# A change to a kernel

A Trainium2 kernel in raw Bass. Each change is traced through the code before it is run; then its result is given, and at the end why.

## The inputs

From the reference program:

~~~python
D_MODEL = 1024
BATCH = 1
SEQ = 1024
DEPTH = 1
GRID_W = 64
CTX_LEN = 256
HEAD_DIM = 64
A_HEADS = 8
A_KV_HEADS = 2
A_WINDOW = 128
A_BLOCK = 128
B_HEADS = 8
NA_MAX_KH = 8
NA_KW = 16
NA_ROW_BLOCK = 2
A_WIDTH = A_HEADS * HEAD_DIM
A_KV_WIDTH = A_KV_HEADS * HEAD_DIM
B_WIDTH = B_HEADS * HEAD_DIM
MIX_WIDTH = A_WIDTH + B_WIDTH
IN_COLS = A_WIDTH + 2 * A_KV_WIDTH + 3 * B_WIDTH
FFN_HIDDEN = -(-8 * D_MODEL // (3 * 256)) * 256
N_MOD = 6
ROPE_BASE = 10000.0
EPS = 1e-6
CHUNK = 64
N_MIXERS = 4
GLA_HEADS = 4
GLA_DK = (D_MODEL // 2) // GLA_HEADS
GLA_DV = D_MODEL // GLA_HEADS
GLA_GATE_RANK = 16
GLA_TAU = 16.0
GLA_IN = 2 * GLA_HEADS * GLA_DK + 2 * GLA_HEADS * GLA_DV + GLA_GATE_RANK
POOL_WINDOWS = (2, 4, 8, 16)
POOL_GROUPS = len(POOL_WINDOWS)
POOL_GW = D_MODEL // POOL_GROUPS
SSD_DINNER = 2 * D_MODEL
SSD_HEADDIM = 64
SSD_HEADS = SSD_DINNER // SSD_HEADDIM
SSD_GROUPS = 4
SSD_HPG = SSD_HEADS // SSD_GROUPS
SSD_STATE = 128
SSD_CONV = 4
SB_HEADS = 16
def setup_inputs(seed=0):
    out = dict(first_inputs(seed))
    for name, value in second_inputs(seed + 1).items():
        if name != "x":
            out[name + "_2"] = value
    return out
def setup_inputs(seed=0):
    import zlib
    import numpy as np
    out = dict(_drawn_inputs(seed))
    spreads = {}
    factors = {'norm1_g': 3.813,
     'qn_a': 8.0,
     'kn_a': 8.0,
     'sink_a': 8.0,
     'qn_b': 8.0,
     'kn_b': 8.0,
     'rpb_b': 8.0,
     'on_a': 3.027,
     'on_b': 3.03,
     'ffn_norm_w_2': 4.519,
     'final_norm_w_2': 2.851,
     'gla_norm_w_2': 5.305,
     'ffn_conv_b_2': 4.504}
    for name, (base, spread) in spreads.items():
        noise = np.random.default_rng([zlib.crc32(name.encode()), seed]).standard_normal(out[name].shape)
        drawn = base * np.exp(spread * noise) if base else spread * noise
        out[name] = __import__('jax').numpy.asarray(drawn.astype(out[name].dtype))
    for name, factor in factors.items():
        out[name] = (out[name] * factor).astype(out[name].dtype)
    return out
~~~

## The kernel

This version passes the check below. Parts that the changes do not touch are left out, as marked.

~~~python
from contextlib import ExitStack
import numpy as np
import concourse.bass as bass
from concourse import mybir
F = mybir.dt.float32
R = mybir.dt.float32r
BF = mybir.dt.bfloat16
ALU = mybir.AluOpType
ACT = mybir.ActivationFunctionType
AX = mybir.AxisListType.X
KB = 1024
BIG = 1.0e30
# ... lines 13 to 21 left out
DNG = [5, 5, 4, 4, 4]
NH = 22
def slab_plan():
    plan = [("mod", m) for m in range(16)]
# ... lines 26 to 30 left out
        for kind, a in order:
# ... lines 32 to 36 left out
    plan += ffn("f1", "d1")
    plan += [("gl", 0)] + [("gk", m) for m in range(4)] + [("gv", m) for m in range(8)]
    plan += [("gq", m) for m in range(4)] + [("gr", m) for m in range(8)]
    plan += [("go", m) for m in range(8)]
    plan += ffn("f2", "d2")
    return plan
def ffn_order():
    order, done, start = [], 0, 0
    for g, n in enumerate(DNG):
        while done < min(start + n + 1, NH):
            order.append(("gu", done))
            done += 1
        order.append(("dn", g))
        start += n
    return order
def activation(*a, **k):
    return lambda e: e.activation(*a, **k)
def matmul(*a, **k):
    return lambda e: e.matmul(*a, **k)
def memset(*a, **k):
    return lambda e: e.memset(*a, **k)
def reciprocal(*a, **k):
    return lambda e: e.reciprocal(*a, **k)
def scalar_tensor_tensor(*a, **k):
    return lambda e: e.scalar_tensor_tensor(*a, **k)
def tensor_copy(*a, **k):
    return lambda e: e.tensor_copy(*a, **k)
def tensor_reduce(*a, **k):
    return lambda e: e.tensor_reduce(*a, **k)
def tensor_scalar(*a, **k):
    return lambda e: e.tensor_scalar(*a, **k)
def tensor_tensor(*a, **k):
    return lambda e: e.tensor_tensor(*a, **k)
def tensor_tensor_reduce(*a, **k):
    return lambda e: e.tensor_tensor_reduce(*a, **k)
def transpose(*a, **k):
    return lambda e: e.transpose(*a, **k)
def build(nc, T, out):
    B0 = 16512
    names = {}
    def at(name, off, shape, dt):
        return nc.alloc_sbuf_tensor_at(name, shape, dt, offset=off)
    o = B0
    cst = at("cst", o, [128, C_N], F); o += C_N * 4
    vec = at("vec", o, [128, V_N], F); o += V_N * 4
    mv = at("mv", o, [128, M_N], F); o += M_N * 4
    idb = at("idb", o, [128, 128], BF); o += 256
    mlb = at("mlb", o, [128, 128], BF); o += 256
    mrb = at("mrb", o, [128, 128], BF); o += 256
    snk = at("snk", o, [128, 16], F); o += 64
    csl = at("csl", o, [128, 16], F); o += 64
    nmx = at("nmx", o, [128, 32], F); o += 128
    den = at("den", o, [128, 32], F); o += 128
    rdn = at("rdn", o, [128, 32], F); o += 128
# ... lines 91 to 98 stand in the diff
    AH = o
    hh = at("hh", o, [128, 8, 1024], R); o += 32 * KB
    hl = at("hl", o, [128, 8, 1024], R); o += 32 * KB
    U = o
    with ExitStack() as ctx:
        sem = lambda n: ctx.enter_context(nc.semaphore(n))
        S = [ctx.enter_context(nc.psum_tensor(f"S{i}", [128, 1024], F)) for i in range(3)]
        M = [ctx.enter_context(nc.psum_tensor(f"M{i}", [128, 512], F)) for i in range(2)]
        class Queue:
            def __init__(self, name):
                self.name, self.sem, self.n, self.items, self.seen = name, sem("s_" + name), 0, [], {}
            def wait(self, *toks):
                for s, v in toks:
                    if self.seen.get(s.name, 0) < v:
                        self.seen[s.name] = v
                        self.items.append(lambda e, s=s, v=v: e.wait_ge(s, v))
            def run(self, f, *toks):
                self.wait(*toks)
                self.items.append(f)
            def op(self, f, *toks):
                self.wait(*toks)
                self.n += 1
                self.items.append(lambda e: f(e).then_inc(self.sem, 1))
                return (self.sem, self.n)
        pe, act, dve, pool, sp = (Queue(n) for n in ("pe", "act", "dve", "pool", "sp"))
        def load(s, n, dst, src, *toks):
            sp.run(lambda e: e.dma_start(dst, src).then_inc(s, 16), *toks)
            return (s, 16 * n)
        class Ring:
            def __init__(self, n):
                self.n, self.i, self.readers = n, 0, [()] * n
            def take(self):
                k = self.i % self.n
                self.i += 1
                return k, self.readers[k]
        slots = Ring(3)
        mslot = Ring(2)
        plan = slab_plan()
        s_raw = [sem(f"s_raw{i}") for i in range(3)]
# ... lines 138 to 144 stand in the diff
            if kind == "mod":
                return T["w_mod0"][m], 1024
            if kind in ("d1", "d2"):
                g = m // 8
                k0, k = sum(DNG[:g]), DNG[g]
                return T["w_" + kind][m % 8][:, 128 * k0:128 * (k0 + k)], 128 * k
# ... lines 151 to 162 stand in the diff
                return
            cur["split"] += 1
# ... lines 165 to 171 stand in the diff
            r = raw[:, j, 0:n]
            a = act.op(activation(h, r, ACT.Copy), loaded[i], *free)
            b = pool.op(tensor_tensor(l, r, h.bitcast(F), ALU.subtract), a, loaded[i], *free)
# ... lines 175 to 186 stand in the diff
            k_, w_i, wt = next_slab(kind)
            j, free = slots.take()
            pe.wait(*wt)
            pe.wait(*free)
            if ctx_act is not None:
                jc, cfree = mslot.take()
                pe.wait(*cfree)
            for k in range(kt):
                pe.wait(*toks[k])
                wk, vk = wh[:, k_, k, 0:mm], wl[:, k_, k, 0:mm]
                for n, (w, x) in enumerate(((wk, hi), (wk, lo), (vk, hi))):
                    st, en = k == 0 and n == 0, k == kt - 1 and n == 2
                    for c in range(0, width, 512):
                        last = (matmul(
                            S[j][0:mm, c:c + 512], w, x[:, k, c:c + 512], start=st, stop=en))
                        if en and c == width - 512 and ctx_act is None:
                            tok = pe.op(last)
                        else:
                            pe.run(last)
                    if ctx_act is not None:
                        cx = ctx_act[0] if n != 1 else ctx_act[1]
                        f = (matmul(
                            M[jc][0:mm, 0:256], w, cx[:, k, :], start=st, stop=en))
                        if en:
                            tok = pe.op(f)
                        else:
                            pe.run(f)
            w_free[w_i] = (tok,)
            if ctx_act is not None:
                return j, jc, tok
            return j, tok
# ... lines 218 to 225 stand in the diff
        hcl = at("hcl", U + 8 * KB, [128, 8, 256], R)
        P_QB, P_KA, P_KB, P_V = U, U + 16 * KB, U + 21 * KB, U + 41 * KB
        P_QA, P_CS = U + 66 * KB, U + 82 * KB
        P_SQ, P_RS, P_RP, P_VT = U + 90 * KB, U + 95 * KB, U + 100 * KB, U + 100 * KB
        qb = at("qb", P_QB, [128, 4, 1024], F)
        ka = at("ka", P_KA, [128, 1280], F)
        kb = at("kb", P_KB, [128, 4, 1280], F)
        vv = at("vv", P_V, [128, 10, 640], F)
        qa = at("qa", P_QA, [128, 4, 1024], F)
        cs = at("cs", P_CS, [128, 2, 1024], F)
        sq = at("sq", P_SQ, [128, 1280], F)
        rs = at("rs", P_RS, [128, 1280], F)
        rp = at("rp", P_RP, [128, 1024], F)
        vt = at("vt", P_VT, [128, 1280], F)
        xw = at("xw", P_V, [128, 8, 1280], F)
        xq = at("xq", P_KA, [128, 3, 1280], F)
        s_xw = [sem(f"s_xw{i}") for i in range(8)]
        t_xw = []
        for k in range(8):
            t_xw.append(load(s_xw[k], 1, xw[:, k, :], T["xT"][k]))
            if k in (1, 3, 5):
                load_slab()
        t_cs = load(sem("s_cs"), 1, cs[:, :, :], T["cs"])
        t_sil = act.op(activation(csl[:, :], csl[:, :], ACT.Silu), t_c)
# ... lines 250 to 259 stand in the diff
        for k in range(8):
            a, free = xqr.take()
            t = act.op(activation(xq[:, a, :], xw[:, k, :], ACT.Square), t_xw[k], *free)
            pe.wait(t, t_c)
            for c, d in ((0, S[j][:, 0:512]), (512, S[j][:, 512:1024]), (1024, M[jc][:, 0:256])):
                f = (matmul(
                    d, cst[:, C_ONE:C_ONE + 128], xq[:, a, c:c + min(512, 1280 - c)], start=k == 0, stop=k == 7))
                if c == 1024:
                    t_ms = pe.op(f)
                else:
                    pe.run(f)
            xqr.readers[a] = (t_ms,)
        act.op(activation(rs[:, 0:1024], S[j][:, :], ACT.Ln, bias=EPS), t_ms)
        t = act.op(activation(rs[:, 1024:1280], M[jc][:, 0:256], ACT.Ln, bias=EPS))
        slots.readers[j] = mslot.readers[jc] = (t,)
        t_rs = act.op(activation(rs[:, :], rs[:, :], ACT.Exp, scale=-0.5), t)
        t_xr = []
        for k in range(8):
            eng = pool if k % 2 else dve
            t_xr.append(eng.op(tensor_tensor(xw[:, k, :], xw[:, k, :], rs[:, :], ALU.mult), t_rs, t_xw[k]))
        jm, mfree = mslot.take()
        pe.wait(t_sil, *mfree)
        for m in range(16):
            while cur["split"] <= m:
                split_slab()
            for k in range(8):
                f = (matmul(
                    M[jm][:, 2 * m:2 * m + 2], raw[:, m % 3, 128 * k:128 * k + 128], csl[:, 2 * k:2 * k + 2],
                    start=k == 0, stop=k == 7))
                pe.wait(loaded[m])
                if k == 7:
                    t = pe.op(f)
                else:
                    pe.run(f)
            raw_free[m] = (t,)
            load_slab()
        at_slab["i"] = 16
        mp = M[jm][:, 0:32].rearrange("p (m c) -> p c m", c=2)
        t1 = dve.op(tensor_tensor(mv[:, M_MOD:M_MOD + 16], mp[:, 0, :], vec[:, V_BMOD:V_BMOD + 16], ALU.add), t)
        t2 = dve.op(tensor_tensor(mv[:, M_CMOD:M_CMOD + 16], mp[:, 1, :], vec[:, V_BMOD:V_BMOD + 16], ALU.add))
        mslot.readers[jm] = (t1, t2)
        t1 = dve.op(scalar_tensor_tensor(mv[:, M_G1:M_G1 + 8], mv[:, M_MOD + 8:M_MOD + 16], 1.0,
                                                     vec[:, V_N1:V_N1 + 8], ALU.add, ALU.mult), t2)
        t_g = dve.op(scalar_tensor_tensor(mv[:, M_GC:M_GC + 8], mv[:, M_CMOD + 8:M_CMOD + 16], 1.0,
                                                      vec[:, V_N1:V_N1 + 8], ALU.add, ALU.mult), t1)
        t_h = []
        for k in range(8):
            xk = xw[:, k, :]
            ta = act.op(activation(xk[:, 0:1024], xk[:, 0:1024], ACT.Identity,
                        bias=mv[:, M_MOD + k:M_MOD + k + 1], scale=mv[:, M_G1 + k:M_G1 + k + 1]), t_g, t_xr[k])
            tb = act.op(activation(xk[:, 1024:1280], xk[:, 1024:1280], ACT.Identity,
                        bias=mv[:, M_CMOD + k:M_CMOD + k + 1], scale=mv[:, M_GC + k:M_GC + k + 1]))
            dve.op(tensor_copy(hh[:, k, :], xk[:, 0:1024]), tb)
            tc_ = dve.op(tensor_copy(hch[:, k, :], xk[:, 1024:1280]))
            td = pool.op(tensor_tensor(hl[:, k, :], xk[:, 0:1024], hh[:, k, :].bitcast(F), ALU.subtract), tc_, tb)
            te = dve.op(tensor_tensor(hcl[:, k, :], xk[:, 1024:1280], hch[:, k, :].bitcast(F), ALU.subtract), tc_)
            t_h.append((te, td))
        units = [("k", ka[:, :], vec[:, V_KA:V_KA + 1], True)]
# ... lines 318 to 321 left out
        t_ready = {}
        free_sq, free_vt, free_rp = [()], [()], [()]
        st = {}
        def stage0(u):
            kind, dst, g, rope = units[u]
# ... lines 327 to 333 left out
            if kind == "v":
                d = (sq if dst % 2 else vt)[:, :]
                dve.wait(*free_vt[0], *free_rp[0], *free_sq[0])
# ... lines 337 to 346 left out
        def stage1(u):
            kind, dst, g, rope = units[u]
            j, free = slots.take()
            cx = kind != "q"
            if cx:
                jc, cfree = mslot.take()
                pe.wait(*cfree)
            pe.wait(*free)
            if kind == "v":
                pe.wait(st[u])
                src = sq if dst % 2 else vt
                for i in range(10):
                    d = S[j][:, 128 * i:128 * i + 128] if i < 8 else M[jc][:, 128 * (i - 8):128 * (i - 7)]
                    f = transpose(d, src[:, 128 * i:128 * i + 128], ID)
                    if i == 9:
                        t = pe.op(f)
                    else:
                        pe.run(f)
                if dst % 2:
                    free_sq[0] = (t,)
                else:
                    free_vt[0] = (t,)
                c = 128 * dst
                act.op(activation(vv[:, 0:8, c:c + 128], S[j][:, :].rearrange("p (a b) -> p a b", b=128), ACT.Copy), t)
                tt = act.op(activation(vv[:, 8:10, c:c + 128], M[jc][:, 0:256].rearrange("p (a b) -> p a b", b=128), ACT.Copy))
                slots.readers[j] = mslot.readers[jc] = (tt,)
                t_ready[u] = (tt,)
                return
            w = 1280 if cx else 1024
            t = act.op(activation(sq[:, 0:w], dst[:, 0:w], ACT.Square), st[u], *free_sq[0])
            pe.wait(t)
            blk = cst[:, C_BLK:C_BLK + 128]
            pe.run(matmul(S[j][:, 0:512], blk, sq[:, 0:512], start=True, stop=True))
            f = matmul(S[j][:, 512:1024], blk, sq[:, 512:1024], start=True, stop=True)
            if cx:
                pe.run(f)
                t = pe.op(matmul(M[jc][:, 0:256], blk, sq[:, 1024:1280], start=True, stop=True))
            else:
                t = pe.op(f)
            free_sq[0] = (t,)
            w = 1280 if cx else 1024
            tt = act.op(activation(rs[:, 0:1024], S[j][:, :], ACT.Ln, bias=EPS), t, *st.get("rs_free", ()))
            slots.readers[j] = (tt,)
            if cx:
                tt = act.op(activation(rs[:, 1024:1280], M[jc][:, 0:256], ACT.Ln, bias=EPS))
                mslot.readers[jc] = (tt,)
            tt = act.op(activation(rs[:, 0:w], rs[:, 0:w], ACT.Exp, scale=-0.5), tt)
            tt = dve.op(scalar_tensor_tensor(dst[:, 0:w], dst[:, 0:w], g, rs[:, 0:w], ALU.mult, ALU.mult), tt, t_qg, st[u])
            st["rs_free"] = (tt,)
            st[u, "n"] = tt
            t_ready[u] = (tt,)
        def stage2(u):
            kind, dst, g, rope = units[u]
            if not rope:
                return
            j, free = slots.take()
            pe.wait(st[u, "n"], *free)
            pm = cst[:, C_PERM:C_PERM + 128]
            pe.run(matmul(S[j][:, 0:512], pm, dst[:, 0:512], start=True, stop=True))
            t = pe.op(matmul(S[j][:, 512:1024], pm, dst[:, 512:1024], start=True, stop=True))
            ta = dve.op(tensor_tensor(rp[:, :], S[j][:, :], cs[:, 1, :], ALU.mult), t, t_cs, *free_rp[0], *free_vt[0])
            slots.readers[j] = (ta,)
            tb = pool.op(tensor_tensor(dst[:, 0:1024], dst[:, 0:1024], cs[:, 0, :], ALU.mult), t, t_cs, st[u, "n"])
            tb = pool.op(tensor_tensor(dst[:, 0:1024], dst[:, 0:1024], rp[:, :], ALU.add), ta, tb)
            free_rp[0] = (tb,)
            t_ready[u] = (tb,)
        nu = len(units)
        for s in range(nu + 2):
            if s < nu:
                stage0(s)
            if 1 <= s <= nu:
# ... lines 418 to 614 stand in the diff
                       vec[:, V_N2:V_N2 + 8], ALU.add, ALU.mult), t)
        xt = at("xt", U, [128, 8, 1024], F)
        x2 = at("x2", U + 32 * KB, [128, 1024], F)
        sqt = at("sqt", U + 36 * KB, [128, 2, 1024], F)
        rs2 = at("rs2", U + 44 * KB, [128, 1024], F)
        tt_ = at("tt_", U + 48 * KB, [128, 3, 1024], F)
        s_xt = [sem(f"s_xt{i}") for i in range(8)]
        att_done = (it["b", "o"], (pe.sem, pe.n))
# ... lines 623 to 629 stand in the diff
                t = act.op(activation(osq[:, :], buf[:, b, :], ACT.Square,
                           accum_out=oss[:, c:c + 1]), it["ab"[n], "o"], *att_done, (act.sem, act.n))
        t = act.op(activation(ors[:, :], oss[:, :], ACT.Ln, bias=EPS, scale=1.0 / 512), t)
        t_or = act.op(activation(ors[:, :], ors[:, :], ACT.Exp, scale=-0.5), t)
        t_on = []
        for n, buf in enumerate((oa, ob)):
            for b in range(8):
                eng = dve if b % 2 else pool
                t_on.append(eng.op(tensor_scalar(buf[:, b, :], buf[:, b, :],
                            ors[:, 8 * n + b:8 * n + b + 1], None, ALU.mult), t_or))
        t_h = [[] for _ in range(8)]
        for n, buf in enumerate((oa, ob)):
            for f_ in range(4):
                j, free = slots.take()
                pe.wait(*free)
                for b in range(8):
                    pe.wait(t_on[8 * n + b])
                    f = transpose(S[j][:, 128 * b:128 * b + 128],
                                                                        buf[:, b, 128 * f_:128 * f_ + 128], ID)
                    if b == 7:
                        t = pe.op(f)
                    else:
                        pe.run(f)
                k = 4 * n + f_
                g = vec[:, V_ONA + k:V_ONA + k + 1]
                ta = act.op(activation(hh[:, k, :], S[j][:, :], ACT.Copy, scale=g), t, *att_done)
                tb = dve.op(scalar_tensor_tensor(hl[:, k, :], S[j][:, :], g,
                            hh[:, k, :].bitcast(F), ALU.mult, ALU.subtract), ta, *att_done)
                slots.readers[j] = (ta, tb)
                t_h[k] = (ta, tb)
        sqr = Ring(2)
        x2s = {"tok": (), "free": ()}
        def square(k, tok, X):
            a, free = sqr.take()
            t = act.op(activation(sqt[:, a, :], X[:, k, :], ACT.Square), *tok, *free, *x2s.get("ovl", ()))
            if k == 0:
                t = pool.op(tensor_copy(x2[:, :], sqt[:, a, :]), t, *x2s["free"])
            else:
                t = pool.op(tensor_tensor(x2[:, :], x2[:, :], sqt[:, a, :], ALU.add), t, *x2s["tok"])
            sqr.readers[a] = (t,)
            x2s["tok"] = (t,)
        def rstd():
            j, free = slots.take()
            pe.wait(*free, *x2s["tok"])
            one = cst[:, C_ONE:C_ONE + 128]
            pe.run(matmul(S[j][:, 0:512], one, x2[:, 0:512], start=True, stop=True))
            t = pe.op(matmul(S[j][:, 512:1024], one, x2[:, 512:1024], start=True, stop=True))
            x2s["free"] = (t,)
            t = act.op(activation(rs2[:, :], S[j][:, :], ACT.Ln, bias=EPS), t)
            slots.readers[j] = (t,)
            return act.op(activation(rs2[:, :], rs2[:, :], ACT.Exp, scale=-0.5), t)
        ttr = Ring(3)
        def normed(G, SH, toks):
            t_rs = rstd()
            out_ = []
            for k in range(8):
# ... lines 686 to 694 left out
                ta = dve.op(tensor_copy(hh[:, k, :], y), t)
                tb = dve.op(tensor_tensor(hl[:, k, :], y, hh[:, k, :].bitcast(F), ALU.subtract), ta)
# ... lines 697 to 708 left out
        sqr.readers = [(t_or,)] * 2
# ... lines 710 to 718 left out
        def emit_hidden(j_, y, ty, r, ring_k):
            q = j_ % 6
            ta = dve.op(tensor_copy(fh[:, q, :], y), ty, *hid_free.get(j_ - 6, ()))
            tb = pool.op(tensor_tensor(fl[:, q, :], y, fh[:, q, :].bitcast(F), ALU.subtract), ty, ta)
            hid[j_] = (ta, tb)
            return tb
        def down(kind, g, gate, final):
            k0, n = sum(DNG[:g]), DNG[g]
            for m in range(8):
                k_, w_i, wt = next_slab(kind)
                j, free = slots.take()
                pe.wait(*wt, *free)
                for k in range(n):
                    q = (k0 + k) % 6
                    pe.wait(*hid[k0 + k])
# ... lines 734 to 749 left out
        sgr.readers = prr.readers = None
        sgr.readers, prr.readers = [t_h[-1]] * 2, [t_h[-1]] * 2
        x2s["ovl"] = ()
        for kind, a in ffn_order():
            if kind == "gu":
                jg, tg = gemm("f1g", 8, 128, hh, hl, t_h)
                s_, free = sgr.take()
                p_, pfree = prr.take()
# ... lines 758 to 763 left out
                tb = emit_hidden(a, pr[:, p_, :], t, None, None)
# ... lines 765 to 767 left out
        ttr.readers = [prr.readers[0] + prr.readers[1] + sgr.readers[0] + sgr.readers[1]] * 3
        s_sp = sem("s_spill")
        for k in range(8):
            t_sp = load(s_sp, k + 1, T["spill"][k], xt[:, k, :], *t_xt[k])
        act.wait(*ttr.readers[0])
# ... lines 773 to 785 left out
        t_w2 = load(sem("s_w2"), 1, wg2[0:17, :], T["w_gate2"], *ffn_done)
# ... lines 787 to 789 left out
        slots.readers[j] = (t_glr,)
        jg, free = mslot.take()
# ... lines 792 to 796 left out
        dring.readers = [dfree, dfree]
        jz, zfree = slots.take()
        zring = Ring(2)
        zring.readers = [zfree, zfree]
        pe.wait(*free)
        for i in range(8):
            z, zf = zring.take()
            Z = S[jz][:, 512 * z:512 * z + 512]
# ... lines 805 to 807 left out
            ta = act.op(activation(ge[:, a, :], Z, ACT.Abs), t, *gf, *ffn_done)
            ta = act.op(activation(ge[:, a, :], ge[:, a, :], ACT.Exp, scale=-1.0), ta)
            ta = act.op(activation(ge[:, a, :], ge[:, a, :], ACT.Ln, bias=1.0), ta)
            tb = dve.op(scalar_tensor_tensor(gz[:, a, :], Z, 0.0, ge[:, a, :], ALU.min, ALU.subtract),
# ... lines 812 to 828 left out
        mslot.readers[jg] = (t_ege,)
        slots.readers[jd] = dring.readers[0] + dring.readers[1]
        slots.readers[jz] = zring.readers[0] + zring.readers[1]
# ... lines 832 to 834 left out
        def g_fin(u):
            kind, m, a, t = u
            j, free = slots.take()
            pe.wait(t, *free)
# ... lines 839 to 874 left out
        kvr.readers = [slots.readers[2], slots.readers[2], mslot.readers[0], mslot.readers[1]]
# ... lines 876 to 882 left out
        def kv(h, c):
            b, free = kvr.take()
            pe.wait(*free, t_kd[h], t_v[2 * h], t_v[2 * h + 1])
            p0, i = 64 * (c % 2), c // 2
# ... lines 887 to 898 left out
        def oo(h, c, s, t):
            pe.wait(t, t_q[h], *o_rd[0], *o_rd[1])
# ... lines 901 to 909 left out
        def head_out(h, t):
            O = vo[:, h, :, :].rearrange("p a b -> p (a b)")
            ta = act.op(activation(O[:, 0:1024], S[0][:, :], ACT.Copy), t)
            tb = dve.op(tensor_copy(O[:, 1024:2048], S[1][:, :]), t)
# ... lines 914 to 929 left out
        slots.readers = [o_rd[0], o_rd[1], kvr.readers[0] + kvr.readers[1]]
        mslot.readers = [kvr.readers[2], kvr.readers[3]]
        def head_norm(h):
            O = vo[:, h, :, :].rearrange("p a b -> p (a b)")
            j, free = slots.take()
            pe.wait(*free)
            for d in range(2):
                t = act.op(activation(gsq[:, :], O[:, 1024 * d:1024 * d + 1024], ACT.Square),
                           *t_gn[h], *free_gsq[0], *ffn_done)
                pe.wait(t)
# ... lines 940 to 968 left out
        r_done = (pe.sem, pe.n)
        t_h = []
        for m in range(8):
            Od, t = t_o[m]
            ta = dve.op(tensor_copy(hh[:, m, :], Od), t, r_done)
            tb = pool.op(tensor_tensor(hl[:, m, :], Od, hh[:, m, :].bitcast(F), ALU.subtract), t, ta, r_done)
# ... lines 975 to 983 left out
        ttr.readers = [t_h[-1]] * 3
# ... lines 985 to 990 left out
        sqr.readers = [x2s["tok"]]
        t_z = [dve.op(memset(ub[:, i, 0:2], 0.0), *t, *x2s["tok"]) for i in range(2)]
        ubr = Ring(2)
        ubr.readers = [(t_z[1],), (t_z[1],)]
# ... lines 995 to 1008 left out
        for kind, a in ffn_order():
            if kind == "gu":
# ... lines 1011 to 1017 left out
                tb = emit_hidden(a, tv_[:, 0, :], t, None, None)
# ... lines 1019 to 1023 left out
        j, free = slots.take()
        pe.wait(*free, *x2s["tok"])
# ... lines 1026 to 1030 left out
        s_out = sem("s_out")
        for k in range(8):
            ta = dve.op(scalar_tensor_tensor(fo[:, k, :], xt[:, k, :], vec[:, V_FIN + k:V_FIN + k + 1],
                        rs3[:, :], ALU.mult, ALU.mult), t, *t_xt[k])
            t_out = load(s_out, k + 1, out[k], fo[:, k, :], ta)
        sp.wait(t_out)
# ... lines 1037 to 1039 left out
        def _(e):
# ... lines 1041 to 1043 left out
        def _(e):
# ... lines 1045 to 1047 left out
        def _(e):
# ... lines 1049 to 1051 left out
        def _(e):
# ... lines 1053 to 1055 left out
        def _(e):
# ... lines 1057 to 1080 left out
def bias_index():
    dr = np.zeros((128, 23, 64), int)
    dc = np.zeros((128, 23, 64), int)
    ok = np.zeros((128, 23, 64), bool)
    q = np.arange(128)
    qr, qc = q // 64, q % 64
    kc = np.arange(64)
    c0 = np.clip(qc - 8, 0, 48)
# ... lines 1089 to 1105 left out
def layout(i):
# ... lines 1107 to 1126 left out
    cc = np.stack([cols(i["c"][0]), cols(i["c_ctx"])], 2)
# ... lines 1128 to 1136 left out
    qa, ka, va, qb, kb, vb = np.split(w, np.cumsum([512, 128, 128, 512, 512]), axis=1)
# ... lines 1138 to 1143 left out
    dr, dc, ok = bias_index()
    A["bias"] = np.where(ok[None], i["rpb_b"][0][:, dr, dc], f(-BIG)).astype(f)
    g = i["gla_w_in_2"][0]
    q, k, vv, r, gl = np.split(g, np.cumsum([512, 512, 1024, 1024]), axis=1)
# ... lines 1148 to 1157 left out
def kernel(**inputs):
# ... lines 1159 to 1162 left out
    T = {}
    for name, a in arrays.items():
        T[name] = nc.dram_tensor(f"in_{name}", a.shape, mybir.dt.from_np(a.dtype), kind="ExternalInput").ap()
    T["spill"] = nc.dram_tensor("spill", (8, 128, 1024), F).ap()
# ... lines 1167 to 1171 left out
~~~

## The check

Each version is built for the chip and then run in the instruction-level simulator with its race detector on. The run must end, and the outputs must be finite and agree with the reference within bounds. A version can fail by a data race, a semaphore race, a deadlock, NaN or inf, wrong values, a read of memory that it has not written, or a refusal by the build. The simulator fills memory that was never written with NaN and refuses most reads of bytes that still belong to an earlier tile.

## Change 1, to the kernel above

~~~diff
--- before.py
+++ after.py
@@ -91,8 +91,9 @@
     oss = at("oss", o, [128, 16], F); o += 64
     ors = at("ors", o, [128, 16], F); o += 64
     ege = at("ege", o, [128, 4, 16], F); o += 256
-    one1 = at("one1", o, [128, 128], F); o += 512
+    dsn = at("dsn", o, [128, 32], F); o += 128
     o = (o + 31) // 32 * 32
+    A_RAW, A_W = o, o + 12 * KB
     raw = at("raw", o, [128, 3, 1024], F); o += 12 * KB
     wh = at("wh", o, [128, 2, 8, 128], R); o += 8 * KB
     wl = at("wl", o, [128, 2, 8, 128], R); o += 8 * KB
@@ -138,7 +139,7 @@
         raw_free, w_free = {}, {}
         loaded, split = {}, {}
         cur = {"load": 0, "split": 0, "w": 0}
-        extra = []
+        raw_gate, w_gate = [], []
         def src_of(kind, m):
             if kind == "raw":
                 return T["w_modT"][m], 1024
@@ -151,12 +152,12 @@
             return T["w_" + kind][m], 1024
         def load_slab():
             i = cur["load"]
-            if i >= len(plan):
+            if i >= (len(plan) if raw_gate else 34):
                 return
             cur["load"] += 1
             src, n = src_of(*plan[i])
             j = i % 3
-            loaded[i] = load(s_raw[j], i // 3 + 1, raw[:, j, 0:n], src, *(raw_free[i - 3] if i >= 3 else ()))
+            loaded[i] = load(s_raw[j], i // 3 + 1, raw[:, j, 0:n], src, *(raw_free[i - 3] if i >= 3 else ()), *raw_gate)
         def split_slab():
             i = cur["split"]
             if i >= len(plan):
@@ -165,7 +166,7 @@
             if plan[i][0] in ("mod", "raw"):
                 return
             n, j, k = src_of(*plan[i])[1], i % 3, cur["w"] % 2
-            free = w_free.get(cur["w"] - 2, ())
+            free = w_free.get(cur["w"] - 2, ()) + tuple(w_gate)
             cur["w"] += 1
             h = wh[:, k, :, :].rearrange("p a b -> p (a b)")[:, 0:n]
             l = wl[:, k, :, :].rearrange("p a b -> p (a b)")[:, 0:n]
@@ -175,12 +176,14 @@
             raw_free[i] = (a, b)
             split[i] = (k, cur["w"] - 1, (a, b))
             load_slab()
-        at_slab = {"i": 0}
+        at_slab = {"i": 0, "hold": 34}
         def next_slab(kind):
             i = at_slab["i"]
             at_slab["i"] += 1
             assert plan[i][0] == kind, (plan[i], kind)
-            while cur["split"] < min(i + 2, len(plan)):
+            if i >= at_slab["hold"]:
+                at_slab["hold"] = len(plan)
+            while cur["split"] < min(i + 2, at_slab["hold"]):
                 split_slab()
             return split[i]
         def gemm(kind, kt, mm, hi, lo, toks, width=1024, ctx_act=None):
@@ -218,8 +221,7 @@
         s_c = sem("s_c")
         load(s_c, 1, cst[:, :], T["cst"])
         load(s_c, 2, vec[:, :], T["vec"])
-        load(s_c, 3, csl[:, :], T["cc"])
-        t_c = load(s_c, 4, snk[0:1, 0:8], T["sink"])
+        t_c = load(s_c, 3, csl[:, :], T["cc"])
         ID = cst[:, C_ID:C_ID + 128]
         EPS = cst[:, C_EPS:C_EPS + 1]
         hch = at("hch", U, [128, 8, 256], R)
@@ -250,10 +252,8 @@
         t_idb = act.op(activation(idb[:, :], ID, ACT.Copy))
         act.op(activation(mlb[:, :], cst[:, C_ML:C_ML + 128], ACT.Copy))
         t_msk = act.op(activation(mrb[:, :], cst[:, C_MR:C_MR + 128], ACT.Copy))
-        t_snk = act.op(activation(snk[0:1, 8:16], snk[0:1, 0:8], ACT.Copy, scale=-1.0))
         dve.op(tensor_scalar(mv[:, M_QA:M_QA + 1], vec[:, V_QA:V_QA + 1], -0.125, None, ALU.mult), t_c)
         t_qg = dve.op(tensor_scalar(mv[:, M_QB:M_QB + 1], vec[:, V_QB:V_QB + 1], -0.125, None, ALU.mult))
-        t_one = dve.op(memset(one1[:, :], 1.0))
         xqr = Ring(3)
         j, _ = slots.take()
         jc, _ = mslot.take()
@@ -418,197 +418,246 @@
                 stage1(s - 1)
             if s >= 2:
                 stage2(s - 2)
-        P_HL = AH + 32 * KB
-        pp = at("pp", P_HL, [128, 2, 840], F)
-        pt = at("pt", P_HL + 7 * KB, [128, 2, 7, 128], F)
-        bt = at("bt", P_HL + 15 * KB, [128, 2, 1472], F)
-        cb = at("cb", AH, [128, 1024], F)
-        mr = at("mr", AH + 4 * KB, [128, 2, 1024], F)
+        pp = at("pp", AH, [128, 3, 896], F)
+        pth = at("pth", AH + 11 * KB, [128, 2, 7, 128], R)
+        ptl = at("ptl", AH + 18 * KB, [128, 2, 7, 128], R)
+        qh = at("qh", AH + 25 * KB, [128, 2, 1024], R)
+        ql = at("ql", AH + 33 * KB, [128, 2, 1024], R)
+        kh = at("kh", AH + 41 * KB, [128, 2, 1280], R)
+        kl = at("kl", AH + 51 * KB, [128, 2, 1280], R)
+        ohl = at("ohl", AH + 61 * KB, [128, 2, 4, 64], F)
+        vh = at("vh", U + 98 * KB, [128, 2, 10, 128], R)
+        bt = at("bt", A_RAW, [128, 2, 1472], F)
+        cb = at("cb", A_W, [128, 1024], F)
+        mr = at("mr", A_W + 4 * KB, [128, 3, 1024], F)
         oa = at("oa", P_CS, [128, 8, 512], F)
         ob = at("ob", P_QA, [128, 8, 512], F)
-        t_cb = load(sem("s_cb"), 1, cb[:, :], T["c_row"].to_broadcast([128, 1024]), st[nu - 1])
+        p1 = (st[nu - 1], *st["rs_free"], *free_sq[0], *free_vt[0], *free_rp[0])
+        t_cb = load(sem("s_cb"), 1, cb[:, :], T["c_row"].to_broadcast([128, 1024]), *p1)
+        t_sk = load(sem("s_sk"), 1, snk[:, 0:8], T["sink"].to_broadcast([128, 8]))
         t_cbs = act.op(activation(cb[:, :], cb[:, :], ACT.Silu), t_cb)
-        s_mr = [sem("s_mr0"), sem("s_mr1")]
-        mr_free = {}
-        t_mods = []
+        t_snk = act.op(activation(snk[:, 8:16], snk[:, 0:8], ACT.Copy, scale=-1.0), t_sk)
+        s_mr = [sem(f"s_mr{i}") for i in range(3)]
+        mr_free, t_mods = {}, []
+        def mod_load(n):
+            if n < 32:
+                st["mr", n] = load(s_mr[n % 3], n // 3 + 1, mr[:, n % 3, :], T["w_modT"][n], *p1,
+                                   *mr_free.get(n - 3, ()))
         def mod_col(n):
-            def ld(n):
-                return load(s_mr[n % 2], n // 2 + 1, mr[:, n % 2, :], T["w_modT"][n], st[nu - 1], *mr_free.get(n - 2, ()))
-            if n == 0:
-                st["mr", 0], st["mr", 1] = ld(0), ld(1)
-            t = dve.op(tensor_tensor_reduce(mr[:, n % 2, :], mr[:, n % 2, :], cb[:, :], 1.0, 0.0,
+            t = dve.op(tensor_tensor_reduce(mr[:, n % 3, :], mr[:, n % 3, :], cb[:, :], 1.0, 0.0,
                        ALU.mult, ALU.add, mv[:, M_RAW + 16 + n:M_RAW + 17 + n]), st["mr", n], t_cbs)
             mr_free[n] = (t,)
             t_mods.append(t)
-            if n + 2 < 32:
-                st["mr", n + 2] = ld(n + 2)
+            mod_load(n + 3)
         s_bt = [sem("s_bt0"), sem("s_bt1")]
-        bt_free = {}
-        t_bt = {}
+        bt_free, t_bt = {}, {}
         def bias_table(h):
-            t = load(s_bt[h % 2], h // 2 + 1, bt[:, h % 2, :], T["bias"][h], st[nu - 1], *bt_free.get(h - 2, ()))
-            t_bt[h] = t
+            t_bt[h] = load(s_bt[h % 2], h // 2 + 1, bt[:, h % 2, :], T["bias"][h], *p1, *bt_free.get(h - 2, ()))
         def bias_neg(h):
             t_bt[h] = act.op(activation(bt[:, h % 2, :], bt[:, h % 2, :], ACT.Copy, scale=-1.0), t_bt[h])
-        items = []
-        for h in range(8):
-            for b in range(8):
-                lo_ = max(b - 1, 0)
-                hi_ = min(b + 1, 7)
-                items.append(("a", h, b, 128 * lo_, 128 * (hi_ - lo_ + 1)))
+        heads = []
+        for p in range(4):
+            heads += [("a", p, p), ("a", p + 4, p)]
+        for p in range(4):
+            heads += [("b", 2 * p, p + 4), ("b", 2 * p + 1, p + 4)]
         start = [0, 0, 0, 128, 256, 384, 512, 512]
         size = [512, 512, 576, 576, 576, 576, 512, 512]
         bcol = [6 * 64, 4 * 64, 896, 896, 896, 896, 2 * 64, 0]
-        for h in range(8):
+        items = []
+        for n, (kind, h, p) in enumerate(heads):
             for b in range(8):
-                items.append(("b", h, b, start[b], size[b]))
-        srd, ptr = Ring(2), Ring(3)
+                if kind == "a":
+                    b0, b1 = max(b - 1, 0), min(b + 1, 7)
+                    items.append((n, kind, h, p, b, 128 * b0, 128 * (b1 - b0 + 1)))
+                else:
+                    items.append((n, kind, h, p, b, start[b], size[b]))
+        srd, ptr, pring, ptring = Ring(2), Ring(2), Ring(3), Ring(2)
         srd.readers = [slots.readers[0], slots.readers[1]]
-        banks = [S[2][:, 0:512], S[2][:, 512:1024], M[0][:, :]]
-        ptr.readers = [slots.readers[2], slots.readers[2], mslot.readers[0]]
-        o_free = [mslot.readers[1]]
-        pring, ptring = Ring(2), Ring(2)
-        av_last = {}
+        banks = [S[2][:, 0:512], S[2][:, 512:1024]]
+        ptr.readers = [slots.readers[2], slots.readers[2]]
+        o_free = [mslot.readers[0], mslot.readers[1]]
         it = {}
+        q_rd, k_rd, v_rd, t_qk, t_vh = {}, {}, {}, {}, {}
+        def k_slot(p):
+            return 0 if p < 4 else (p - 3) % 2
+        def prep_pair(p):
+            s_, free = p % 2, q_rd.get(p - 2, ())
+            q, u = (qa[:, p, :], 10 + p) if p < 4 else (qb[:, p - 4, :], 10 + p)
+            ta = dve.op(tensor_copy(qh[:, s_, :], q), *t_ready[u], *p1, *free)
+            tb = pool.op(tensor_tensor(ql[:, s_, :], q, qh[:, s_, :].bitcast(F), ALU.subtract), ta, *t_ready[u], *p1, *free)
+            toks = (ta, tb)
+            if p == 0 or p >= 4:
+                z = k_slot(p)
+                k, u = (ka[:, :], 0) if p == 0 else (kb[:, p - 4, :], p - 3)
+                free = k_rd.get(z, ())
+                ta = dve.op(tensor_copy(kh[:, z, :], k), *t_ready[u], *p1, *free)
+                tb = pool.op(tensor_tensor(kl[:, z, :], k, kh[:, z, :].bitcast(F), ALU.subtract), ta, *t_ready[u], *p1, *free)
+                st["kt", p] = (ta, tb)
+            else:
+                st["kt", p] = st["kt", 0]
+            t_qk[p] = toks + st["kt", p]
+        def prep_v(n):
+            z = n % 2
+            c = 64 * n if n < 2 else 128 + 64 * (n - 8)
+            u = 5 if n < 2 else 6 + (n - 8) // 2
+            free = v_rd.get(z, ())
+            v = vv[:, :, c:c + 64]
+            h_, l_ = vh[:, z, :, 0:64], vh[:, z, :, 64:128]
+            ta = dve.op(tensor_copy(h_, v), *t_ready[u], *p1, *free)
+            tb = pool.op(tensor_tensor(l_, v, h_.bitcast(F), ALU.subtract), ta, *t_ready[u], *p1, *free)
+            t_vh[z, n >= 8] = (ta, tb)
         def qk(i):
-            kind, h, b, k0, L = items[i]
+            n, kind, h, p, b, k0, L = items[i]
             s_, free = srd.take()
             D = S[s_]
+            p0 = 64 * (n % 2)
+            z = k_slot(p)
+            Q = [x[p0:p0 + 64, p % 2, 128 * b:128 * b + 128] for x in (qh, ql)]
+            K = [x[p0:p0 + 64, z, :] for x in (kh, kl)]
+            pe.wait(*t_qk[p], t_msk, *free)
+            w = 256 + L
+            parts = [(0, 256, 1024, None)]
+            n1 = min(256, L)
             if kind == "a":
-                p0 = 64 * (h // 4)
-                q = qa[p0:p0 + 64, h % 4, 128 * b:128 * b + 128]
-                kk = ka[p0:p0 + 64, :]
-                pe.wait(*t_ready[0], *t_ready[10 + h % 4], t_msk, t_snk, t_one)
+                m = (256, mlb) if b > 0 else (384, mrb)
+                parts.append((256, 256 + n1, k0, m))
+                if L > 256:
+                    parts.append((512, w, k0 + 256, (512, mrb)))
             else:
-                p0 = 64 * (h % 2)
-                q = qb[p0:p0 + 64, h // 2, 128 * b:128 * b + 128]
-                kk = kb[p0:p0 + 64, h // 2, :]
-                pe.wait(*t_ready[1 + h // 2], *t_ready[14 + h // 2])
-            pe.wait(*free)
-            n1 = min(256, L)
-            pe.run(matmul(D[:, 0:256], q, kk[:, 1024:1280], start=True, stop=True))
-            left = kind == "a" and b > 0
-            f = matmul(D[:, 256:256 + n1], q, kk[:, k0:k0 + n1], start=True,
-                                   stop=not (left or (kind == "a" and b == 0)))
-            pe.run(f)
-            if left:
-                pe.run(matmul(D[:, 256:384], idb[:, :], mlb[:, :], start=False, stop=True))
-            elif kind == "a":
-                pe.run(matmul(D[:, 384:512], idb[:, :], mrb[:, :], start=False, stop=True))
-            if L > 256:
-                f = matmul(D[:, 512:256 + L], q, kk[:, k0 + 256:k0 + L], start=True, stop=kind == "b")
-                if kind == "b":
-                    t = pe.op(f)
-                else:
-                    pe.run(f)
-                    pe.run(matmul(D[:, 512:640], idb[:, :], mrb[:, :], start=False, stop=True))
-            w = 256 + L
+                parts += [(256, 512, k0, None), (512, w, k0 + 256, None)]
+            for c0, c1, kc, m in parts:
+                for x, (a_, b_) in enumerate(((0, 0), (0, 1), (1, 0))):
+                    f = matmul(D[:, c0:c1], Q[a_], K[b_][:, kc:kc + c1 - c0], start=x == 0, stop=x == 2 and m is None)
+                    if c1 == w and x == 2 and m is None:
+                        t = pe.op(f)
+                    else:
+                        pe.run(f)
+                if m is not None:
+                    f = matmul(D[:, m[0]:m[0] + 128], idb[:, :], m[1][:, :], start=False, stop=True)
+                    if c1 == w:
+                        t = pe.op(f)
+                    else:
+                        pe.run(f)
+            q_rd[p] = (t,)
+            k_rd[z] = (t,)
+            col = b + 8 * (n % 4)
+            nm = nmx[:, col:col + 1]
+            old = it.get(("col", col), ())
             if kind == "a":
-                t = pe.op(matmul(D[:, w:w + 1], one1[0:1, :], snk[0:1, 8 + h:9 + h], start=True, stop=True))
-                w += 1
-            col = b + 8 * (h % 2) + 16 * (kind == "b")
-            nm = nmx[:, col:col + 1]
-            if kind == "a":
-                t = dve.op(tensor_reduce(nm, D[:, 0:w], AX, ALU.min), t, *it.get("nm", {}).get(col, ()))
+                t = dve.op(tensor_reduce(nm, D[:, 0:w], AX, ALU.min), t, *old)
+                t = dve.op(tensor_scalar(nm, nm, snk[:, 8 + h:9 + h], None, ALU.min), t, t_snk)
             else:
                 bc = bcol[b]
-                t = dve.op(tensor_reduce(nm, D[:, 0:256], AX, ALU.min), t, *it.get("nm", {}).get(col, ()))
+                t = dve.op(tensor_reduce(nm, D[:, 0:256], AX, ALU.min), t, *old)
                 t = dve.op(tensor_tensor_reduce(D[:, 256:w], D[:, 256:w], bt[:, h % 2, bc:bc + L], 1.0, nm,
                            ALU.add, ALU.min, nm), t, t_bt[h])
                 bt_free[h] = (t,)
             pk, pfree = pring.take()
             t = act.op(activation(pp[:, pk, 0:w], D[:, 0:w], ACT.Exp, bias=nm, scale=-1.0,
-                       accum_out=den[:, col:col + 1]), t, *pfree, *it.get("den", {}).get(col, ()))
-            it.setdefault("nm", {})[col] = (t,)
+                       accum_out=den[:, col:col + 1]), t, *pfree, *old)
             srd.readers[s_] = (t,)
             it[i] = (pk, t)
         def tr(i):
-            kind, h, b, k0, L = items[i]
+            n, kind, h, p, b, k0, L = items[i]
             pk, t = it[i]
             pe.wait(t)
-            n = (256 + L + 127) // 128
+            nt = (256 + L + 127) // 128
             tk, tfree = ptring.take()
             toks = []
             for half in range(2):
-                tiles = list(range(4 * half, min(4 * half + 4, n)))
+                tiles = list(range(4 * half, min(4 * half + 4, nt)))
                 if not tiles:
                     continue
                 bk, free = ptr.take()
                 pe.wait(*free)
-                full = [x for x in tiles if 128 * x + 128 <= 256 + L]
                 for x in tiles:
-                    kw = min(128, 256 + L - 128 * x)
-                    f = (transpose(
-                        banks[bk][0:kw, 128 * (x - 4 * half):128 * (x - 4 * half) + 128], pp[:, pk, 128 * x:128 * x + kw], ID))
+                    f = transpose(banks[bk][:, 128 * (x - 4 * half):128 * (x - 4 * half) + 128],
+                                  pp[:, pk, 128 * x:128 * x + 128], ID)
                     if x == tiles[-1]:
                         tp = pe.op(f)
                     else:
                         pe.run(f)
                 pring.readers[pk] = (tp,)
-                m = len(full)
-                if m:
-                    src = banks[bk][:, 0:128 * m]
-                    dst = pt[:, tk, 4 * half:4 * half + m, :].rearrange("p a b -> p (a b)")
-                    if half == 0:
-                        te = act.op(activation(dst, src, ACT.Copy), tp, *tfree)
-                    else:
-                        te = dve.op(tensor_copy(dst, src), tp, *tfree)
-                    toks.append(te)
-                if m < len(tiles):
-                    te = dve.op(tensor_copy(pt[0:64, tk, 4 * half + m, :],
-                                banks[bk][0:64, 128 * m:128 * m + 128]), tp, *tfree)
-                    toks.append(te)
-                ptr.readers[bk] = (te,)
-            it[i, "t"] = (tk, toks, n)
+                src = banks[bk][:, 0:128 * len(tiles)]
+                H, Lo = (y[:, tk, 4 * half:4 * half + len(tiles), :].rearrange("p a b -> p (a b)") for y in (pth, ptl))
+                ta = act.op(activation(H, src, ACT.Copy), tp, *tfree)
+                tb = dve.op(tensor_tensor(Lo, src, H.bitcast(F), ALU.subtract), tp, ta, *tfree)
+                toks += [ta, tb]
+                ptr.readers[bk] = (ta, tb)
+            it[i, "t"] = (tk, toks, nt)
         def av(i):
-            kind, h, b, k0, L = items[i]
-            tk, toks, n = it[i, "t"]
+            n, kind, h, p, b, k0, L = items[i]
+            tk, toks, nt = it[i, "t"]
+            ok = b // 4
             pe.wait(*toks)
-            if b == 0:
-                pe.wait(*o_free[0])
-                if kind == "a":
-                    pe.wait(*t_ready[5])
-                else:
-                    pe.wait(*t_ready[6 + h // 2])
-            vc = 64 * (h // 4) if kind == "a" else 128 + 64 * h
-            tiles = [8, 9] + [k0 // 128 + x for x in range(n - 2)]
+            if b % 4 == 0:
+                pe.wait(*o_free[ok], *t_vh[n % 2, kind == "b"])
+            tiles = [8, 9] + [k0 // 128 + x for x in range(nt - 2)]
+            O = M[ok][:, 128 * (b % 4):128 * (b % 4) + 128]
             for x, v in enumerate(tiles):
-                kw = min(128, 256 + L - 128 * x)
-                f = (matmul(M[1][:, 64 * b:64 * b + 64], pt[0:kw, tk, x, :],
-                     vv[0:kw, v, vc:vc + 64], start=x == 0, stop=x == n - 1))
-                if x == n - 1:
+                V = vh[:, n % 2, v, :]
+                pe.run(matmul(O, pth[:, tk, x, :], V, start=x == 0, stop=False))
+                f = matmul(O, ptl[:, tk, x, :], V, start=False, stop=x == nt - 1)
+                if x == nt - 1:
                     t = pe.op(f)
                 else:
                     pe.run(f)
             ptring.readers[tk] = (t,)
-            if b == 7:
-                c = 8 * (h % 2) + 16 * (kind == "b")
-                dst = (oa if kind == "a" else ob)[:, :, 64 * h:64 * h + 64]
-                r = dve.op(reciprocal(rdn[:, c:c + 8], den[:, c:c + 8]), it[i][1], *it.get(("rd", c), ()))
-                it.setdefault("den", {}).update({c + x: (r,) for x in range(8)})
-                t = dve.op(tensor_tensor(dst, M[1][:, :].rearrange("p (a b) -> p a b", b=64),
-                           rdn[:, c:c + 8].unsqueeze(2).to_broadcast([128, 8, 64]), ALU.mult), t, r)
-                it["rd", c] = (t,)
-                o_free[0] = (t,)
-                it[kind, "o"] = t
+            v_rd[n % 2] = (t,)
+            if b % 4 == 3:
+                c = 8 * (n % 4) + 4 * ok
+                dst = (oa if kind == "a" else ob)[:, 4 * ok:4 * ok + 4, 64 * h:64 * h + 64]
+                dc = den[:, c:c + 4]
+                if kind == "a":
+                    te = act.op(activation(dsn[:, c:c + 4], nmx[:, c:c + 4], ACT.Exp, bias=snk[:, h:h + 1]), it[i][1], t_sk)
+                    te = dve.op(tensor_tensor(dc, dc, dsn[:, c:c + 4], ALU.add), te)
+                else:
+                    te = it[i][1]
+                r = dve.op(reciprocal(rdn[:, c:c + 4], dc), te)
+                R4 = rdn[:, c:c + 4].unsqueeze(2).to_broadcast([128, 4, 64])
+                O4 = M[ok][:, :].rearrange("p (a b) -> p a b", b=128)
+                ta = dve.op(tensor_tensor(dst, O4[:, :, 0:64], R4, ALU.mult), t, r, *p1)
+                tb = dve.op(tensor_tensor(ohl[:, ok, :, :], O4[:, :, 64:128], R4, ALU.mult), *it.get(("ohl", ok), ()))
+                o_free[ok] = (tb,)
+                tb = pool.op(tensor_tensor(dst, dst, ohl[:, ok, :, :], ALU.add), ta, tb)
+                it["ohl", ok] = (tb,)
+                for x in range(4):
+                    it["col", c + x] = (r,)
+                it[kind, "o"] = tb
+        t_pz = dve.op(memset(pp[:, :, 832:896], 0.0), *p1)
+        pe.wait(t_pz)
         bias_table(0)
         bias_table(1)
+        for n in range(3):
+            mod_load(n)
+        prep_pair(0)
+        prep_v(0)
+        prep_v(1)
         NI = len(items)
-        mods = 0
         for i in range(NI + 2):
             if i < NI:
-                if items[i][0] == "b" and items[i][2] == 0:
-                    bias_neg(items[i][1])
+                n, kind, h, p, b = items[i][:5]
+                if kind == "b" and b == 0:
+                    bias_neg(h)
                 qk(i)
-                if items[i][0] == "b" and items[i][2] == 7 and items[i][1] + 2 < 8:
-                    bias_table(items[i][1] + 2)
+                if b == 7 and kind == "b" and h + 2 < 8:
+                    bias_table(h + 2)
+                if n % 2 == 0 and b == 4 and p < 7:
+                    prep_pair(p + 1)
+                if b == 4 and 7 <= n < 15:
+                    prep_v(n + 1)
+            if 1 <= i <= NI:
+                tr(i - 1)
             if i >= 2:
                 av(i - 2)
-            if 1 <= i <= NI:
-                tr(i - 1)
-            if i % 4 == 2 and mods < 32:
-                mod_col(mods)
-                mods += 1
+            if i % 4 == 2:
+                mod_col(i // 4)
+            if i == NI - 1:
+                raw_extra = bt_free[6] + bt_free[7]
+        raw_gate.extend(raw_extra)
+        w_gate.extend([t_mods[-1], t_cbs])
+        for _ in range(3):
+            load_slab()
         t = dve.op(tensor_tensor(mv[:, M_MOD + 16:M_MOD + 48], mv[:, M_RAW + 16:M_RAW + 48],
                    vec[:, V_BMOD + 16:V_BMOD + 48], ALU.add), t_mods[-1])
         t_mod = dve.op(scalar_tensor_tensor(mv[:, M_G2:M_G2 + 8], mv[:, M_MOD + 32:M_MOD + 40], 1.0,
@@ -623,7 +672,7 @@
         t_xt = [(load(s_xt[k], 1, xt[:, k, :], T["xT"][k][:, 0:1024], *att_done),) for k in range(8)]
         osq = at("osq", U + 32 * KB, [128, 512], F)
         slots.readers = [srd.readers[0], srd.readers[1], ptr.readers[0] + ptr.readers[1]]
-        mslot.readers = [ptr.readers[2], o_free[0]]
+        mslot.readers = [o_free[0], o_free[1]]
         for n, buf in enumerate((oa, ob)):
             for b in range(8):
                 c = 8 * n + b
~~~

### Trace

1. Hunks in order.
- `one1` (512 B) is replaced by `dsn` [128,32]; `A_RAW`, `A_W` name the `raw` and `wh`/`wl` bytes.
- `raw_gate`, `w_gate` and `hold` stop slab loads and splits at index 34 until attention ends.
- `s_c` has three loads; `t_c` is 48; the sink load, old `t_snk` and `t_one` go.
- New tiles `pp`, `pth`, `ptl`, `qh`, `ql`, `kh`, `kl`, `ohl` lie over `hh`/`hl`; `vh` at U+98 KB; `bt` over `raw`; `cb`, `mr` over `wh`/`wl`; gate tuple `p1`.
- `snk` is broadcast on `s_sk`; `mr` is a ring of 3.
- `qk` does three float32r matmuls per part; `tr` splits hi/lo over two banks of S[2]; `av` writes M[0], M[1]; `col` is `b + 8 * (n % 4)`.
- The main loop runs `tr` before `av`; final `mslot.readers` changes.

2. Slab gating. There are 16 "mod" slabs and 18 units (indices 0 to 17), so 34 slabs precede attention. For i = 33 the split limit is min(35, 34) = 34. After the loop `raw_gate` is filled and three loads issue 34, 35, 36 with counts `i // 3 + 1`, after `raw_free[i - 3]`. At i = 34 `hold` becomes `len(plan)`. `w_gate` holds `t_mods[-1]` and `t_cbs`, the last users of `mr` and `cb`. `bt_free[6] + bt_free[7]` covers the last readers of `bt`. The counts agree.

3. Space. `pp` is 3·896·4 = 10752 B, under 11 KB; `pth`, `ptl` 7 KB each end at 25; `qh`, `ql` end at 41; `kh`, `kl` end at 61; `ohl` ends at 63 of 64 KB. `bt` is 11776 B inside 12 KB. `cb` plus `mr` is 16 KB, equal to `wh` plus `wl`. `vh` is 10 KB, U+98 to U+108. In bytes: `raw`, `wh`, `wl`, `hh`, `hl` are 94208, plus B0 16512, plus 110592 gives 221312; 229376 leaves 8064 for the small tiles and `cst`, `vec`, `mv`, whose sizes are left out.

4. Does `vh` collide with live data? It overlaps `rs` (U+95 to 100) and `rp`/`vt` (from U+100); `p1` carries `rs_free`, `free_vt`, `free_rp`. `oa` spans U+82 to U+98 and stops at `vh`. `ob` covers `qa`, first written at n = 8, after `prep_pair(3)` read it at i = 36; the DVE chain through `t_qk` and PE orders that.

5. `mod_col(i // 4)`: i runs to 129; i % 4 == 2 gives 2 to 126, so n = 0 to 31. Each `s_mr` slot reload waits `mr_free[n - 3]`, leaving one DMA in flight per semaphore.

6. V slots. Kind "a" heads alternate h = p and p+4, so `n % 2` is the KV head, matching `prep_v(0)`, `prep_v(1)` at columns 0 and 64. In the loop `prep_v(n + 1)` starts at n = 7, b = 4, i = 60, writing slot z = 8 % 2 = 0. The last reader of slot 0 is head 6, item 55, issued as `av(55)` at i = 57, so `v_rd[0]` is current. Slot 1 is in use by head 7 and untouched. `prep_pair(p + 1)` at even n waits `q_rd[p - 1]`, complete from the previous pair. For K: p = 4 uses slot 1; p = 5 uses slot 0, written at n = 8, after `k_rd[0]` of n = 7. No overwrite of a live slot.

7. PSUM groups in `qk`. For "a", b = 1: parts (0,256), (256,512), (512,640). Each group finishes before the next `start`, so cleared bits in the shared bank harm nothing; the mask matmul at 256 or 384 adds inside the group just opened. For b = 0, L = 256, w = 512, the mask part has `c1 == w` and yields `t`. For b = 7 the same holds. In `av`, four sequential groups share M[ok]; each is closed before the next begins. `o_free[ok]` is waited at b % 4 == 0 and set to the DVE `tb`, the later reader.

8. Does `tr` read only written bytes of `pp`? The old code limited the width with `kw = min(128, 256 + L - 128 * x)`; the new code always reads 128 columns. Widths w: kind "a" 512 or 640; kind "b" 768 or 832. For w = 832, nt = 7, and tile 6 reads columns 768 to 896. Exp writes 0 to 832; `memset(pp[:, :, 832:896], 0.0)` writes the rest, with `pe.wait(t_pz)`. V tiles for b = 5: k0 = 384, tiles 3 to 7, in range. The zero rows null the extra keys. Covered.

9. `den`, `nmx`, `dsn`, `rdn`. Column reuse comes four heads later and waits `it["col", col]`, the reciprocal, which follows the `dsn` read of `nmx`. The first half (b = 3) uses `it[i][1]` of that item, the latest ACT op of the four. The sink term: scores are negated, nm = −max; `dsn` = exp(nm + sink), correct. The add into `dc` waits `te`, a later ACT count than the accumulations. The `dsn` rewrite has no direct wait, but ACT has passed `old` for those columns. The `rdn` rewrite lost `it["rd", c]`; PE waited `o_free[ok]` in between and ACT follows PE, so `te` orders it transitively.

10. Same-engine reads. `tb = dve.op(tensor_tensor(ohl..., O4[:, :, 64:128], R4...` has no token for `t` or `r`, but the preceding `ta` already put both waits on the DVE queue. Pool's add waits `ta`, `tb`.

11. Bank conflicts in `tr`. ACT copies `src`, then DVE reads it only after `ta`; PE reuses the bank after `(ta, tb)`. With nt = 4 only one bank is taken, and the ring keeps its readers. Does `tfree` cover `pth`? It is the last `av` matmul of item i−2. `tr(i - 1)` now comes before `av(i - 2)`; the slot of item i−1 was last read by `av(i - 3)`, issued one trip earlier, so the token is current.

12. Do the loads over `raw` and `wh` wait for their last users? `cb`, `mr`, `bt` wait `p1`, which includes `st[nu - 1]`, set in left-out `stage0` lines; it is the token handed to `stage1` for the last unit's projection, which is the last gemm, and that gemm waited the split of slab 33. `t_snk` sits on ACT after `t_cbs`, with no cycle. First DVE writes over `hh`/`hl` carry `p1`; ACT writes to `pp`, `pth` follow PE results of `qh`.

13. End of attention. `att_done` holds only `it["b", "o"]` (Pool) and PE; Pool's counter covers earlier "a" adds, each of which waited its DVE writes. `xt` over `qb`, `ka`, `kb` and `osq` follow the prep reads through PE. Legality: float32r operands start at partition 0 or 64 on both sides; no Pool operand is in PSUM; each DVE op has one PSUM input.

14. Weighing. No certain fault was found. The riskiest new access is the full-width transpose of `pp` columns 832 to 896, closed by `memset(pp[:, :, 832:896], 0.0)` and `pe.wait(t_pz)`. Residual risks are the unformed space total at `vh`, reliance on `st[nu - 1]`, and transitive orderings. The version is expected to pass.

Verdict before the run: it passes the check (chance of passing: 60 in 100).

### Result

The version passed the check.

## Why change 1 passed

A near version failed with a data race:

~~~text
RaceCondition: Single-core race (core 0)
WRITE(vh_91) without proper synchronization with prior op READ(rs_78) which is DVE instruction #80, but this WRITE is only synchronized with DVE instructions through #79.
[cut]
~~~

From that version to this one (the hunks that bear on the fault; 10 others are left out):

~~~diff
--- before.py
+++ after.py
@@ -433,6 +433,6 @@
         oa = at("oa", P_CS, [128, 8, 512], F)
         ob = at("ob", P_QA, [128, 8, 512], F)
-        last_in = st[nu - 1]
-        t_cb = load(sem("s_cb"), 1, cb[:, :], T["c_row"].to_broadcast([128, 1024]), last_in)
+        p1 = (st[nu - 1], *st["rs_free"], *free_sq[0], *free_vt[0], *free_rp[0])
+        t_cb = load(sem("s_cb"), 1, cb[:, :], T["c_row"].to_broadcast([128, 1024]), *p1)
         t_sk = load(sem("s_sk"), 1, snk[:, 0:8], T["sink"].to_broadcast([128, 8]))
         t_cbs = act.op(activation(cb[:, :], cb[:, :], ACT.Silu), t_cb)
@@ -504,6 +504,6 @@
             v = vv[:, :, c:c + 64]
             h_, l_ = vh[:, z, :, 0:64], vh[:, z, :, 64:128]
-            ta = dve.op(tensor_copy(h_, v), *t_ready[u], last_in, *free)
-            tb = pool.op(tensor_tensor(l_, v, h_.bitcast(F), ALU.subtract), ta, *t_ready[u], last_in, *free)
+            ta = dve.op(tensor_copy(h_, v), *t_ready[u], *p1, *free)
+            tb = pool.op(tensor_tensor(l_, v, h_.bitcast(F), ALU.subtract), ta, *t_ready[u], *p1, *free)
             t_vh[z, n >= 8] = (ta, tb)
         def qk(i):
~~~

The riskiest place is `vh`. It is [128, 2, 10, 128] at 4 bytes, 10 KB from U+98 KB to U+108 KB. It lies over the last 2 KB of `rs` (U+95 to U+100 KB) and over `rp`/`vt` (from U+100 KB).

The last reader of `rs` is the DVE `scalar_tensor_tensor(dst[:, 0:w], dst[:, 0:w], g, rs[:, 0:w], ...)` in `stage1`, whose token is `st["rs_free"]`. In the near version `prep_v` waited on `*t_ready[u], last_in, *free`, and `last_in = st[nu - 1]` is a `stage0` token, issued before the last `stage1`. The message fits: WRITE(vh_91) is synchronized with DVE through #79, while READ(rs_78) is #80. It does not name the writer. The Pool write in `prep_v` waits on `ta`, a DVE count later than every `stage1` read of `rs`, so the writer is the DVE `tensor_copy(h_, v)`.

The rule comes from the message: a compute write over bytes that an earlier compute instruction reads needs a wait or an explicit drain that covers that reader. The passing version defines `p1 = (st[nu - 1], *st["rs_free"], *free_sq[0], *free_vt[0], *free_rp[0])` and puts `*p1` on both writes in `prep_v`. `rs_free` covers the reader of `rs`; `free_vt` and `free_rp` cover the last users of `vt` and `rp`.

Before this change no attention tile was written over `rs` until `att_done`, except `oa` below U+98 KB. No chip run is shown.

The trace in hindsight. Step 4 decided it: "`p1` carries `rs_free`, `free_vt`, `free_rp`" is the wait that the near version lacked. Step 14 ranked the full-width transpose of `pp` as riskiest; the near run points at `vh` over `rs` instead. The pass settles, for the check only, the space total at `vh` (221312 B plus the small tiles, under 229376), the reliance on `st[nu - 1]`, and the transitive orderings of `dsn` and `rdn` in step 9. Steps 2, 3 and 12 rested on left-out lines: the count of 18 units, the sizes of `cst`, `vec`, `mv`, and the `stage0` token.

To carry over. When a change places a new tile over the bytes of earlier scratch tiles, list every tile in its byte range and check that the first write waits on the last reader of each. A token from an earlier stage of the last unit does not cover readers in its later stages.
